# A change to a kernel

A Trainium2 kernel in raw Bass. Each change is traced through the code before it is run; then its result is given, and at the end why.

## The inputs

From the reference program:

~~~python
D_MODEL = 1024
BATCH = 1
SEQ = 256
DEPTH = 1
N_META = 16
D_MIX = 2 * D_MODEL
EPS = 1e-6
HG_WIDTH = D_MIX // 2
HG_DK = 128
HG_HEADS = HG_WIDTH // 128
HG_DV = HG_WIDTH // HG_HEADS
HG_KEY = HG_HEADS * HG_DK
HG_CHUNK = 16
M2_WIDTH = D_MIX - HG_WIDTH
M2_HEADDIM = 64
M2_HEADS = M2_WIDTH // M2_HEADDIM
M2_STATE = 128
M2_GROUPS = 2
M2_HPG = M2_HEADS // M2_GROUPS
M2_GN = M2_GROUPS * M2_STATE
M2_XBC = M2_WIDTH + 2 * M2_GN
M2_CONV = 4
M2_CHUNK = 64
DT_MIN = 1e-3
DT_MAX = 1e-1
D_FF = 2816
FFN_CONV = 3
PROJ_SIZES = (HG_KEY, HG_KEY, HG_WIDTH, HG_WIDTH, M2_WIDTH, M2_XBC, M2_HEADS)
D_PROJ = sum(PROJ_SIZES)
PROJ_SPLITS = tuple(int(v) for v in np.cumsum(PROJ_SIZES)[:-1])
HEAD_DIM = 64
N_ATT_HEADS = 6
N_KV_GROUPS = 2
ATT_WIDTH = N_ATT_HEADS * HEAD_DIM
KV_WIDTH = N_KV_GROUPS * HEAD_DIM
N_IDX_HEADS = 8
IDX_DIM = 32
TOPK_MAX = 256
Q_BLOCK = 128
CONV_CHANNELS = 384
SHORT_CONV_K = 3
N_CROSS_HEADS = 4
CROSS_WIDTH = N_CROSS_HEADS * HEAD_DIM
MEM_LEN = 256
def setup_inputs(seed=0):
    out = dict(first_inputs(seed))
    for name, value in second_inputs(seed + 1).items():
        if name != "x":
            out[name + "_2"] = value
    return out
def setup_inputs(seed=0):
    import zlib
    import numpy as np
    out = dict(_drawn_inputs(seed))
    spreads = {}
    factors = {'hg_lb_logits': 6.203,
     'ffn_conv_b': 2.864,
     'b_gate_2': 8.0,
     'g_mem_2': 8.0,
     'g_ffn_2': 4.085,
     'g_final_2': 2.729}
    for name, (base, spread) in spreads.items():
        noise = np.random.default_rng([zlib.crc32(name.encode()), seed]).standard_normal(out[name].shape)
        drawn = base * np.exp(spread * noise) if base else spread * noise
        out[name] = jnp.asarray(drawn.astype(out[name].dtype))
    for name, factor in factors.items():
        out[name] = (out[name] * factor).astype(out[name].dtype)
    return out
~~~

## The kernel

This version passes the check below. Parts that the changes do not touch are left out, as marked.

~~~python
from contextlib import ExitStack
from dataclasses import dataclass
import numpy as np
P = 128
D = 1024
KD = D // P
META, SEQ = 16, 256
T1 = META + SEQ
T2 = SEQ
SKIP = META - 2
T1F = T1 - SKIP
FF = 2816
MF = FF // P
HEADS = 8
CHUNK = 16
NCH = T1 // CHUNK
WIN = 2 * CHUNK
M2H = 16
EPS = 1e-6
TOPK = 64
IDX_HEADS = 8
ROT_A, ROT_I = 8, 4
THETA = 500000.0
FILL = -3.0e38
TAKEN = -3.4e38
PENALTY = -1.0e30
NB = T2 // P
C_Q, C_F, C_I, C_G, C_Z, C_X, C_B, C_C, C_DT = 0, 1024, 2048, 3072, 4096, 5120, 6144, 6400, 6656
C2_Q, C2_K, C2_V, C2_QI, C2_KI, C2_WI, C2_BG, C2_CG, C2_U, C2_QC, C2_GATE = (
    0, 384, 512, 640, 896, 928, 936, 1320, 1704, 2088, 2344)
VEC_PARTS = [("norm1", 8), ("hg_norm", 8), ("m2_conv", 48), ("m2_conv_b", 12), ("m2_norm", 8), ("m2_d", 8),
             ("norm2", 8), ("final1", 8), ("f1_conv", 132), ("f1_conv_b", 44), ("lb", 16), ("b_gate", 24),
             ("short", 9), ("g_mix", 8), ("g_mem", 8), ("g_ffn", 8), ("f2_conv", 132), ("g_final", 8)]
VEC, NVEC = {}, 0
# ... lines 35 to 37 left out
CON_PARTS = [("ident", P), ("ones", T1), ("reset", 2 * T1), ("eps", 1),
             ("rot_a", P), ("rot_i", P), ("cos_a", T2), ("sin_a", T2), ("cos_i", T2), ("sin_i", T2)]
CON, NCON = {}, 0
# ... lines 41 to 44 left out
NRAW, NSPLIT, SLAB = 4, 3, 2048
NSQ = 3
STAT = 7
BLOCKS = [(0, T1, P), (T1, T1 - P, P), (2 * T1 - P, T1 - 2 * P, T1 - 2 * P)]
# ... lines 49 to 84 left out
def columns(w, c, n, k0=0, nk=KD):
    return w[k0 * P:(k0 + nk) * P, c:c + n].rearrange("(k p) n -> p k n", p=P)
def make_slabs(A):
    slabs = []
    def add(w, col, tiles, x, tokens, nk=KD, wk0=0, first=True, last=True):
        width = sum(m for _, _, m in tiles)
        c0, parts = 0, []
        for kind, arg, m in tiles:
            parts.append((kind, arg, c0, m))
            c0 += m
        slabs.append(Slab(len(slabs), nk, width, [(0, width, columns(w, col, width, wk0, nk), 0, P)],
                          x, tokens, parts, first, last))
    def pieces(tiles, x="g"):
        c0, ps, parts = 0, [], []
        for kind, arg, m, cols in tiles:
            for off, w, col in cols:
                ps.append((c0 + off, w, columns(A["w_in_2"], col, w), 0, P))
            parts.append((kind, arg, c0, m))
            c0 += m
        slabs.append(Slab(len(slabs), KD, c0, ps, x, T2, parts))
    add(A["w_in"], C_DT, [("dt", 0, M2H)], "n1", T1)
    for p in range(4):
        for kind, col in (("f", C_F), ("q", C_Q), ("v", C_I), ("g", C_G)):
# ... lines 108 to 110 left out
    for kind, q in (("z", 0), ("z", 1), ("x", 0), ("x", 1), ("a", 0), ("z", 2), ("x", 2), ("a", 1), ("z", 3),
                    ("x", 3), ("a", 2), ("a", 3)):
# ... lines 113 to 125 left out
            def q_tile(r):
                return "q2", r, P, [(0, 64, C2_Q + 64 * r), (64, 64, C2_Q + 64 * (3 + r))]
# ... lines 128 to 159 left out
def low_engine(n, half):
    return "vector" if n < 35 else "pool"
def plan(slabs):
    order, made = [], set()
    def put(*stage):
        order.append(stage)
        made.add(stage)
    background, held_back = [], []
    def later(stage, ticks=4):
        held_back.append([ticks, stage])
    def flush():
        while held_back:
            put(*held_back.pop(0)[1])
    def advance():
        for g in list(background):
            if next(g, "end") == "end":
                background.remove(g)
    def tick(steps):
        for h in list(held_back):
            h[0] -= 1
            if h[0] <= 0:
                held_back.remove(h)
                put(*h[1])
        for _ in range(steps):
            advance()
    def finish(*gens):
        for g in gens:
            while g in background:
                tick(1)
# ... lines 189 to 236 left out
    def norm_tile(name, k, parts=True, ticks=3):
        if parts:
            put("part", name, k)
        put("square", name, k)
        if k == (3 if name in ("s0", "s1") else KD - 1):
            later(("sum", name), ticks)
    def norm_finish(name):
        if ("sum", name) not in made:
            flush()
        put("fin", name)
    def after_xbc(m):
        for step in ("taps", "tanh", "out"):
            yield
            put("xbc_" + step, m)
        pads.remove(m)
    def after_z(m):
        yield
        put("z_silu", m)
    def after_ffn(tag, kind, m):
        yield
        put("f_taps", tag, kind, m)
        yield
        if kind == "gate":
            put("f_silu", tag, m)
            return
        put("f_mul", tag, m)
        yield
        put("f_high", tag, m)
        yield
        put("f_low", tag, m)
# ... lines 267 to 272 left out
        if kind in ("q2", "qi", "k", "ki") and len(ropes) >= 4 and ropes[len(ropes) - 4] not in made:
# ... lines 274 to 290 left out
        elif kind in ("q2", "qi", "k", "ki"):
# ... lines 292 to 319 left out
    def q_silu(p):
        yield
        put("q_tanh", p)
        yield
        put("q_silu", p)
# ... lines 325 to 366 left out
    def hg_pair(p):
        for j in range(2):
            yield from hg_head(2 * p + j)
    def hg_parts():
        while ("head_norm", HEADS - 1) not in made:
            yield
        for h in range(HEADS):
            put("mixA", h)
            yield
# ... lines 376 to 395 left out
    def m2_scores():
        while ("head_norm", HEADS - 1) not in made:
            yield
        for g in range(2):
            while ("xbc_out", 8 + g) not in made or ("xbc_out", 10 + g) not in made:
                yield
            for _ in range(2):
                yield
            put("cb", g)
            yield
    def m2_heads():
        def ready(h):
            m = h // 2
            return ("xbc_out", m) in made and ("cb", m // 4) in made and ("z_silu", m) in made
        head, differences, outputs = 0, None, None
        while head < M2H or differences is not None or outputs is not None:
            new = head if head < M2H and ready(head) else None
            if new is None and differences is None and outputs is None:
                yield
                continue
            if new is not None:
                put("m_spread", new)
            if outputs is not None and outputs % 2 == 0:
                put("m_xcopy", outputs // 2)
            if differences is not None:
                put("m_exp", differences)
            yield
            if new is not None:
                put("m_seg", new)
                if new % 2 == 0:
                    put("m_xturn", new // 2)
            if differences is not None:
                put("m_decay", differences)
            yield
            if outputs is not None:
                put("m_out", outputs)
                if outputs % 2:
                    background.append(m2_tile(outputs // 2))
                    yield
                    if outputs % 8 == 7:
                        yield
                        yield
                        yield
            yield
            outputs, differences = differences, new
# ... lines 441 to 456 left out
    def mem_norm():
        for k in range(KD):
            norm_tile("m", k, ticks=12)
            for _ in range(5):
                yield
        while ("sum", "m") not in made:
            yield
        norm_finish("m")
    def between():
        norm_finish("f")
        put("final1", 0)
        for k in range(KD):
            if k + 1 < KD:
                put("final1", k + 1)
            norm_tile("g", k, ticks=50)
            yield
# ... lines 473 to 490 left out
    def attend(*units):
        active, waiting, since = [], list(units), 4
        while active or waiting:
            if waiting and since >= 4:
                active.append(waiting.pop(0))
                since = 0
            for u in list(active):
                if next(u, "end") == "end":
                    active.remove(u)
            since += 1
            yield
# ... lines 502 to 553 left out
    for kind, q in (("x", 0), ("x", 1), ("a", 0), ("z", 2), ("x", 2), ("a", 1), ("z", 3), ("x", 3), ("a", 2), ("a", 3)):
        while kind in "zx" and q >= 2 and ("m_gate", 2 * q - 3) not in made:
# ... lines 556 to 594 left out
def signals(slabs):
    def of(stage):
        kind, at = stage[0], stage[1:]
# ... lines 598 to 625 left out
            return {"turn_p": 1, "turn_a": int(at[3] == 1)}
        if kind == "a_values":
            return {"value_p": 1, "y_h": int(at[2] == 1), "y_l": int(at[2] == 1)}
        return {
            "part": {"xh": 1, "xl": 1}, "sum": {"sum": 1}, "fin": {"fin": 2},
            "xbc_taps": {"xtap": 3}, "xbc_tanh": {"xth": 1}, "xbc_out": {"xout": 1}, "z_silu": {"zth": 1, "zout": 1},
            "f_taps": {"f_tap": 2}, "f_silu": {"f_sg": 1}, "f_mul": {"f_av": 1}, "f_high": {"f_h": 1}, "f_low": {"f_l": 1},
            "q_tanh": {"qth": 1}, "q_silu": {"qout": 1}, "g_silu": {"gth": 1, "gout": 1},
            "head_scores": {"head_p": 2, "head_a": 1}, "head_mask": {"head_v": 5, "head_a": 3},
            "head_keys": {"head_p": 1, "head_a": 1}, "head_update": {"head_p": 2}, "head_end": {"head_a": 2},
            "head_sum": {"head_sum": 1}, "head_root": {"mean_a": 2}, "head_norm": {"norm_v": 2},
            "mixA": {"mix_ah": 1, "mix_al": 1}, "cb": {"cb_p": 1, "cb_v": 2, "cb_g": 3},
            "m_spread": {"m_spread": 1}, "m_xcopy": {"m_xcopy": 2}, "m_exp": {"m_exp": 2}, "m_seg": {"m_seg": 3},
            "m_xturn": {"m_xturn": 1}, "m_decay": {"m_decay": 3}, "m_out": {"m_out": 1}, "m_gate": {"m_gate": 1, "m_mul": 1},
            "mixB": {"mix_bv": 1, "mix_bh": 1, "mix_bl": 1}, "second_start": {"cpad": 1},
            "final1": {"final1": 1}, "rotate": {"rot_p": 1, "rot_v": 3}, "turn_wi": {"wi_p": 1, "wi_v": 1},
            "turn_v": {"vt_p": 1, "vt_a": 1}, "turn_vm": {"vt_p": 1, "vt_a": 1},
            "index": {"ix_p": 1, "ix_a": 1, "ix_v": 1}, "index_mask": {"ix_g": 1}, "topk": {"top_v": 2},
            "penalty": {"pen_v": 1, "pen_g": 1}, "a_logits": {"log_p": 1}, "a_max": {"max_v": 2}, "a_exp": {"exp_a": 1},
            "a_scale": {"scale_v": 2}, "store": {"final_v": 1},
        }.get(kind, {})
    return of
class Engine:
    def __init__(self, engine):
        self.e, self.passed = engine, {}
    def wait_ge(self, sem, value):
        if value > self.passed.get(sem.name, 0):
            self.e.wait_ge(sem, value)
            self.passed[sem.name] = value
def build_program(nc, A, out):
    from concourse import mybir
    F, R, I32 = mybir.dt.float32, mybir.dt.float32r, mybir.dt.int32
    ALU, ACT, AX = mybir.AluOpType, mybir.ActivationFunctionType, mybir.AxisListType
    MUL, ADD, SUB, MAX, MIN = ALU.mult, ALU.add, ALU.subtract, ALU.max, ALU.min
    ctx = ExitStack()
    with ctx:
        top = [(nc.sbuf_base + 63) // 64 * 64]
        LIMIT = nc.sbuf_top - 64
        def place(name, shape, dt, cursor):
            t = nc.alloc_sbuf_tensor_at(name, list(shape), dt, offset=cursor[0])
            cursor[0] += (int(np.prod(shape[1:])) * 4 + 63) // 64 * 64
            assert cursor[0] <= LIMIT, (name, cursor[0], LIMIT)
            return t
        def keep(name, shape, dt=F):
            return place(name, shape, dt, top)
# ... lines 671 to 677 left out
        H = keep("H", [P, KD, T1])
        XH, XL = keep("XH", [P, KD, T1], R), keep("XL", [P, KD, T1], R)
        SQ = keep("SQ", [P, NSQ, T1])
        ACC = keep("ACC", [P, T1])
# ... lines 682 to 686 left out
        def con_(name, w, rows=P):
            return con[0:rows, CON[name]:CON[name] + w]
        def vcol(name, i):
            return vec[:, VEC[name] + i:VEC[name] + i + 1]
# ... lines 691 to 694 left out
        banks = [ctx.enter_context(nc.psum_tensor(f"bank{i}", [P, 512], F)) for i in range(8)]
# ... lines 696 to 712 left out
        MAH, MAL = place("MAH", [P, 8, T1], R, cur), place("MAL", [P, 8, T1], R, cur)
        MBH, MBL = place("MBH", [P, 8, T1], R, cur), place("MBL", [P, 8, T1], R, cur)
        Z_ = place("m2_Z", [P, 4, T1], F, cur)
# ... lines 716 to 720 left out
        BC = place("m2_BC", [P, 4, T1], F, cur)
        CBW = T1 + 144 + 16
        CBT = place("m2_CBT", [P, 2, CBW], F, cur)
        dtT = place("m2_dtT", [P, 3 * M2H], F, cur)
        nacT = place("m2_nacT", [P, 3 * M2H], F, cur)
        DT = [place(f"m2_dt{i}", [M2H, T1], F, cur) for i in range(4)]
        ac_mid = place("m2_ac_mid", [M2H, T1], R, cur)
        ac_parts, pick = place("m2_ac_parts", [80, T1], R, cur), place("m2_pick", [80, M2H], R, cur)
        over = [phase]
        SEG = [place(f"m2_SEG{i}", [P, CBW], F, c) for i, c in enumerate((over, cur))]
        MT = [place(f"m2_MT{i}", [P, CBW], F, c) for i, c in enumerate((over, cur))]
        XTOK = place("m2_XTOK", [P, 3 * P], F, over)
        X_ = place("m2_X", [P, 4, T1], F, over)
        Y_ = place("m2_Y", [P, 4, T1], F, over)
# ... lines 735 to 737 left out
        AH, AL = place("AH", [P, MF, T2], R, cur), place("AL", [P, MF, T2], R, cur)
        fcv = place("ff_cv", [P, 4, T2], F, cur)
        MEMR = place("MEMR", [P, KD, T2], F, cur)
        MEMH, MEML = place("MEMH", [P, KD, T2], R, cur), place("MEML", [P, KD, T2], R, cur)
        mem_rstd = place("mem_rstd", [P, T2], F, cur)
        MACC = place("mem_acc", [P, T2], F, cur)
        MSQ = place("mem_sq", [P, T2], F, cur)
# ... lines 745 to 764 left out
        PT = place("PT", [P, 2, 4 * P], F, cur)
        CG = place("CG", [P, 3, T2], F, cur)
# ... lines 767 to 770 left out
        YAH, YAL = place("YAH", [P, 3, T2], R, cur), place("YAL", [P, 3, T2], R, cur)
        YCH, YCL = place("YCH", [P, 3, T2], R, cur), place("YCL", [P, 3, T2], R, cur)
        YMH, YML = place("YMH", [P, 2, T2], R, cur), place("YML", [P, 2, T2], R, cur)
        G2 = place("G2", [P, 24, T2], F, cur)
        cur = [phase]
        MG = place("MG", [P, KD, T2], F, cur)
        MGH, MGL = place("MGH", [P, KD, T2], R, cur), place("MGL", [P, KD, T2], R, cur)
        assert cur[0] <= temps_end
        def con2_(name, w):
            return con2[:, CON[name] - NCON1:CON[name] - NCON1 + w]
# ... lines 781 to 788 left out
        S = {name: ctx.enter_context(nc.semaphore(name)) for name in total}
        L = {name: ctx.enter_context(nc.semaphore("landed_" + name))
             for name in ("vec", "h0", "h1", "con", "mask", "heads", "mem", "con2", "out", *("raw%d" % i for i in range(NRAW)))}
        S["lb_v"], S["lb_a"], S["zeros"] = (ctx.enter_context(nc.semaphore(n)) for n in ("lb_v", "lb_a", "zeros"))
        def at(name, *stage, back=0):
            return S[name], value[(name, *stage)] - back
# ... lines 795 to 808 left out
        def evicted(kind, arg):
            return at("evict", "read", *tile_of[kind, arg])
        def lowered(n, half):
            return at("low_" + low_engine(n, half), "low", n, half)
        def tile_done(n, i):
            return at("tile", "mm", n, i, slabs[n].nk - 1)
        def view(t, s):
            return t[:, 0:s.nk * s.width].rearrange("p (k n) -> p k n", k=s.nk)
        def half_of(s, half):
            middle, end = (s.nk + 1) // 2 * s.width, s.nk * s.width
            return slice(0, middle) if half == 0 else slice(middle, end)
        OPERANDS = {"n1": (XH, XL, 0), "mixA": (MAH, MAL, SKIP), "mixB": (MBH, MBL, SKIP), "n2": (XH, XL, 0),
# ... lines 821 to 840 left out
        NORMS = {"n1": (T1, "norm1", ACC, D, rstd, STAT, None), "s0": (T1, None, ACC, 4 * P, rg, STAT, "n1"),
# ... lines 842 to 845 left out
        def norm_source(name, k):
            if name == "n1":
                return H[:, k, :]
            if name == "n2":
                return H[:, k, SKIP:]
            if name == "m":
                return MEMR[:, k, :]
            if name[0] == "s":
                return Y_[:, k, :]
            return H2[k]
        def norm_ready(name, k):
            if name == "n1":
                return L["h%d" % (k // 4)], 16
            if name == "m":
                return L["mem"], 16
            if name == "g":
                return at("final1", "final1", k)
            if name[0] == "s":
                return at("m_mul", "m_gate", 4 * int(name[1]) + k)
            return evicted({"n2": "ob", "f": "down1", "h": "wo", "o": "down2"}[name], k)
        def norm_last(name):
            return 3 if name[0] == "s" else KD - 1
        def adder(name):
            return "add_g" if name == "g" else "add_m" if name == "m" else "add_v"
        IN_BANKS = {"n2": (4, 5), "f": (4, STAT), "h": (4, STAT), "o": (4, STAT), "m": (5, 6)}
        def square_to(name, k):
            T, acc = NORMS[name][0], NORMS[name][2]
            if k == 0:
                return acc[:, 0:T]
            if name in IN_BANKS and k < KD - 1:
                return banks[IN_BANKS[name][k % 2]][:, 0:T]
            return MSQ[:, 0:T] if name == "m" else SQ[:, k % NSQ, 0:T]
        def square_free(name, k):
            ring = 2 if name in IN_BANKS else NSQ
            if k - ring >= 1 and not (name in IN_BANKS and k == KD - 1):
                return at(adder(name), "square", name, k - ring)
            before = NORMS[name][6]
            return at("sum", "sum", before) if before else None
        def hg_half(t, j):
            return t[:, j * T1:(j + 1) * T1]
        def chunks(t):
            return t.rearrange("p (c s) -> p c s", s=CHUNK)
        def padded(t):
            return t.rearrange("p (c s) -> p c s", s=WIN)[:, :, 0:CHUNK]
        def head_parts(h):
            p, j = divmod(h, 2)
            return p, j, kend[:, j * WP:(j + 1) * WP], v_[:, j * WP:(j + 1) * WP], qdec[p % 2][:, j * T1:(j + 1) * T1]
        def seg_halves(t):
            return t[:, 0:416], t[0:16, 416:432]
        def conv_at(kind, m):
            g, col = int(kind[-1]), m + (MF if kind[:-1] == "val" else 0)
            return g, col, "f%d_conv" % g
        def conv_shift(g, k):
            if g == 1:
                return slice(0, T2), slice(T1F - T2 - 2 + k, T1F - 2 + k)
            return slice(2 - k, T2), slice(0, T2 - 2 + k)
        def ffn_bank(g, what, m):
            return banks[bank_of[tile_of["%s%d" % (what, g), m]]]
        def bank_free(n, i):
            kind, arg = slabs[n].tiles[i][:2]
            if kind[:-1] == "gate":
                return at("f_av", "f_mul", int(kind[-1]), arg)
            if kind[:-1] == "val":
                return at("f_l", "f_low", int(kind[-1]), arg)
            if kind in ("mg1", "mg2"):
                return at("mg_v" if kind == "mg1" else "mg_l", "read", n, i)
            return at("evict", "read", n, i)
        def rope_to(kind, arg):
            return kiT[:] if kind == "ki" else kT[:] if kind == "k" else (qiT if kind == "qi" else qT)[:, arg, :]
        def unit_parts(kind, r, e, n):
            half = slice(64 * e, 64 * e + 64)
            if kind == "s":
                return half, qT[half, r, n * P:(n + 1) * P], kT[half, 0:(n + 1) * P], (n + 1) * P
            return half, qcT[half, r, n * P:(n + 1) * P], kmT[half, r, :], T2
        MUL_HALF = 0.5
# ... lines 921 to 943 left out
        def tensor_program(engine):
            pe = Engine(engine)
            def mm(o, lhsT, rhs, start, stop):
                return engine.matmul(o, lhsT, rhs, start=start, stop=stop, skip_group_check=True)
            stat_free = None
            for stage in order:
# ... lines 950 to 1004 left out
                elif kind == "head_scores":
# ... lines 1006 to 1022 left out
                    if h:
                        pe.wait_ge(*at("head_v", "head_out", h - 1, 3))
                    for T in range(4):
                        ins = engine.transpose(banks[4][:, T * P:(T + 1) * P], base_v[:, T * P:(T + 1) * P], ident)
                    ins.then_inc(S["head_p"])
                elif kind == "head_keys":
                    h = a[0]
                    base_k = head_parts(h)[2]
                    pe.wait_ge(*at("head_v", "head_mask", h, back=2))
                    for T in range(4):
                        ins = engine.transpose(banks[3][:, T * P:(T + 1) * P], base_k[:, T * P:(T + 1) * P], ident)
# ... lines 1034 to 1045 left out
                elif kind == "head_out" and a[1] >= 2:
# ... lines 1047 to 1050 left out
                    if s_ == 0:
                        if h:
                            pe.wait_ge(*at("mean_a", "head_mean", h - 1, back=(h - 1) % 2))
                        else:
                            pe.wait_ge(*at("dt_v", "dt", 6))
                        pe.wait_ge(*at("head_a", "head_mask", h))
                        pe.wait_ge(*at("head_v", "head_mask", h, back=1))
                    mm(banks[STAT][:, oc], vtok[j][0:rows, s_ * P:(s_ + 1) * P], score[j][0:rows, oc], s_ == 0, False)
                    for r in range(2 * s_, min(2 * s_ + 2, 9)):
                        if r:
                            end = min((r + 1) * WIN, T1)
                            need = min(2 * s_, 7)
                            pe.wait_ge(*at("head_v", "head_out", h, need // 2, back=1 - need % 2))
                            ins = mm(banks[STAT][:, r * WIN:end], state[:, r - 1, :], queries[:, r * WIN:end], False, True)
                            if r == 8:
                                ins.then_inc(S["head_p"])
                elif kind == "head_sum":
                    pe.wait_ge(*at("head_a", "head_end", a[0]))
                    mm(banks[STAT][:, 0:T1], ones[:, 0:P], SQ[:, a[0] % NSQ, 0:T1], True, True).then_inc(S["head_sum"])
                elif kind == "cb":
                    g = a[0]
                    pe.wait_ge(*at("xout", "xbc_out", 8 + g))
                    pe.wait_ge(*at("xout", "xbc_out", 10 + g))
                    if g == 0:
                        pe.wait_ge(*at("mean_a", "head_mean", HEADS - 1, back=1))
                    else:
                        pe.wait_ge(*at("cb_v", "cb", 0))
                    for jt, (c0, w, rows) in enumerate(BLOCKS):
                        ins = mm(banks[STAT][0:rows, c0:c0 + w], BC[:, g, jt * P:jt * P + rows], BC[:, 2 + g, jt * P:jt * P + w],
                                 jt == 0, True)
                    ins.then_inc(S["cb_p"])
                elif kind == "m_spread":
                    h = a[0]
                    pe.wait_ge(*at("dt_v", "dt", 6))
                    if h:
                        pe.wait_ge(*at("m_seg", "m_seg", h - 1))
                    else:
                        pe.wait_ge(*at("head_v", "head_out", HEADS - 1, 3))
                    pe.wait_ge(*at("dt_a", "dt", 8))
                    pe.wait_ge(*at("dt_v", "dt", 8))
                    mm(banks[4][:, 0:T1], pick[:, h:h + 1].to_broadcast([80, P]), ac_parts[:], True, True
                       ).then_inc(S["m_spread"])
                elif kind == "m_xturn":
                    m = a[0]
                    pe.wait_ge(*at("xout", "xbc_out", m))
                    if m:
                        pe.wait_ge(*at("m_xcopy", "m_xcopy", m - 1))
                    for jt, (c0, w, rows) in enumerate(BLOCKS):
                        ins = engine.transpose(banks[3][0:rows, jt * P:(jt + 1) * P], X_[:, m % 4, jt * P:jt * P + rows], ident)
                    ins.then_inc(S["m_xturn"])
                elif kind == "m_out":
                    h = a[0]
                    e, M = h % 2, MT[h % 2]
                    pe.wait_ge(*at("m_decay", "m_decay", h))
                    pe.wait_ge(*at("m_xcopy", "m_xcopy", h // 2))
                    if h >= 2:
                        pe.wait_ge(*at("m_gate", "m_gate", h // 2 - 1))
                    for jt, (c0, w, rows) in enumerate(BLOCKS):
                        ins = mm(banks[5][64 * e:64 * e + 64, jt * P:T1], XTOK[0:rows, jt * P + 64 * e:jt * P + 64 * e + 64],
                                 M[0:rows, c0:c0 + w], jt == 0, jt == 2)
                    ins.then_inc(S["m_out"])
                elif kind == "rotate":
                    name, arg = a
# ... lines 1114 to 1194 left out
        def scalar_program(engine):
            act = Engine(engine)
            def fn(o, i, func, scale=1.0, bias=0.0):
                return engine.activation(o, i, func, bias=bias, scale=scale)
# ... lines 1199 to 1204 left out
            for stage in order:
# ... lines 1206 to 1317 left out
                elif kind == "head_mask":
# ... lines 1319 to 1323 left out
                    for row, col in ((0, CHUNK), (64, 48)):
                        fn(score[j][row:row + CHUNK, 0:256].rearrange("p (t q) -> p t q", q=64)[:, :, col:col + CHUNK],
                           banks[5][row:row + CHUNK, P:3 * P].rearrange("p (t q) -> p t q", q=64)[:, :, col:col + CHUNK],
                           ACT.Copy).then_inc(S["head_a"])
                elif kind == "head_keys":
                    h = a[0]
                    act.wait_ge(*at("head_p", *stage))
                    fn(ktok[h % 2][:], banks[3][:, :], ACT.Copy).then_inc(S["head_a"])
                elif kind == "head_end":
                    h = a[0]
                    act.wait_ge(*at("head_p", "head_out", h, 6))
                    fn(O_all[:, h, :], banks[STAT][:, 0:T1], ACT.Copy).then_inc(S["head_a"])
                    if h >= NSQ:
                        act.wait_ge(*at("norm_v", "head_norm", h - NSQ, back=1))
# ... lines 1338 to 1340 left out
                elif kind == "head_mean":
# ... lines 1342 to 1344 left out
                    if h % 2 == 0:
                        fn(r, banks[STAT][:, 0:T1], ACT.Copy).then_inc(S["mean_a"])
                    else:
                        fn(r, banks[STAT][:, 0:T1], ACT.Ln, scale=1.0 / P, bias=eps).then_inc(S["mean_a"])
                        act.wait_ge(*at("mean_a", "head_mean", h - 1))
                        fn(before, before, ACT.Ln, scale=1.0 / P, bias=eps).then_inc(S["mean_a"])
                elif kind == "head_root":
                    h = a[0]
                    r, before = SQ[:, h % NSQ, :], SQ[:, (h - 1) % NSQ, :]
                    act.wait_ge(*at("mean_a", "head_mean", h))
                    fn(before, before, ACT.Exp, scale=-0.5).then_inc(S["mean_a"])
                    fn(r, r, ACT.Exp, scale=-0.5).then_inc(S["mean_a"])
                elif kind == "mixA":
                    h = a[0]
                    act.wait_ge(*at("norm_v", "head_norm", HEADS - 1))
                    act.wait_ge(*at("head_p", "head_out", HEADS - 1, 6))
                    fn(MAH[:, h, :], O_all[:, h, :], ACT.Copy).then_inc(S["mix_ah"])
                elif kind == "xbc_tanh":
                    j = xbc_turn[a[0]] % 2
# ... lines 1364 to 1371 left out
                elif kind == "dt" and a[0] == 0:
# ... lines 1373 to 1375 left out
                    act.wait_ge(*at("dt_a", *stage, back=1))
                    fn(e[:], e[:], ACT.Exp, scale=-1.0).then_inc(S["dt_a"])
                elif kind == "dt" and a[0] == 4:
                    act.wait_ge(L["heads"], 16)
                    fn(heads16[:, 2:3], heads16[:, 1:2], ACT.Exp).then_inc(S["dt_a"])
                elif kind == "dt" and a[0] == 7:
                    act.wait_ge(*at("dt_v", "dt", 4))
                    act.wait_ge(S["zeros"], 9)
                    act.wait_ge(L["con"], 16)
                    fn(ac_parts[0:M2H, :], DT[1][:], ACT.Copy).then_inc(S["dt_a"])
                    for r in (0, 32, 64):
                        fn(pick[r:r + M2H, :], con[r:r + M2H, CON["ident"] + r:CON["ident"] + r + M2H], ACT.Copy
                           ).then_inc(S["dt_a"])
                    act.wait_ge(*at("dt_v", *stage))
                    fn(ac_mid[:], DT[2][:], ACT.Copy).then_inc(S["dt_a"])
                elif kind == "dt" and a[0] == 8:
                    act.wait_ge(*at("dt_a", "dt", 7))
                    fn(ac_parts[32:32 + M2H, :], ac_mid[:].bitcast(F), ACT.Copy).then_inc(S["dt_a"])
                elif kind == "m_xcopy":
                    m = a[0]
                    act.wait_ge(*at("m_xturn", "m_xturn", m))
                    if m:
                        act.wait_ge(*at("m_out", "m_out", 2 * m - 1))
                    fn(XTOK[:, 0:2 * P], banks[3][:, 0:2 * P], ACT.Copy).then_inc(S["m_xcopy"])
                    fn(XTOK[0:16, 2 * P:3 * P], banks[3][0:16, 2 * P:3 * P], ACT.Copy).then_inc(S["m_xcopy"])
                elif kind == "m_exp":
                    h = a[0]
                    act.wait_ge(*at("m_seg", "m_seg", h))
                    for part in seg_halves(SEG[h % 2]):
                        fn(part, part, ACT.Exp).then_inc(S["m_exp"])
                elif kind == "mixB":
                    k = a[0]
                    act.wait_ge(*at("mix_bv", *stage))
                    fn(MBH[:, k, 0:T1], Y_[:, k % 4, :], ACT.Copy).then_inc(S["mix_bh"])
                elif kind == "ffn_start":
                    act.wait_ge(*tile_done(last_of["mixB"], 1))
                    engine.dma_start(MEMR[:], A["memT"].rearrange("(k p) t -> p k t", p=P)).then_inc(L["mem"], 16)
                elif kind == "f_silu":
                    g, m = a
                    u = ffn_turn["gate%d" % g, m]
                    act.wait_ge(*at("f_tap", "f_taps", g, "gate", m))
                    fn(ffn_bank(g, "gate", m)[:, 0:T2], fcv[:, u % 4, :], ACT.Silu).then_inc(S["f_sg"])
                elif kind == "f_high":
                    g, m = a
                    act.wait_ge(*at("f_av", "f_mul", g, m))
                    if g == 2 and m == 0:
                        act.wait_ge(*tile_done(last_of["act1.16"], 1))
                    fn(AH[:, m, :], ffn_bank(g, "val", m)[:, 0:T2], ACT.Copy).then_inc(S["f_h"])
                elif kind == "second_start":
                    act.wait_ge(*tile_done(last_of["act1.16"], 1))
                    engine.dma_start(con2[:], A["con"][:, NCON1:NCON]).then_inc(L["con2"], 16)
                elif kind in ("turn_v", "turn_vm"):
                    act.wait_ge(*at("vt_p", kind))
                    if kind == "turn_v":
                        fn(vtok2[:].rearrange("p n c -> p (n c)"), banks[STAT][:, 0:NB * P], ACT.Copy).then_inc(S["vt_a"])
                    else:
                        fn(vmtok[:].rearrange("p n c -> p (n c)"), banks[STAT][:, 0:NB * 2 * P], ACT.Copy).then_inc(S["vt_a"])
                elif kind == "index":
                    n, q = a
# ... lines 1435 to 1437 left out
                elif kind == "a_exp":
# ... lines 1439 to 1444 left out
                    engine.activation(lg, lg, ACT.Exp, bias=soft[:, i, 1:2],
                                      scale=64 ** -0.5, accum_out=soft[:, i, 2:3]).then_inc(S["exp_a"])
                elif kind == "a_turn" and a[3] == 1:
                    name, r, e, n = a
                    w = 3 * P if name == "s" else 4 * P
                    act.wait_ge(*at("turn_p", *stage))
                    if (name, r) != ("s", 0):
                        act.wait_ge(*at("value_p", "a_values", *((name, r - 1) if r else ("s", 2)), e))
                    fn(PT[:, e, 0:w], banks[5][:, 0:w], ACT.Copy).then_inc(S["turn_a"])
                elif kind == "a_values" and a[2] == 1:
                    name, r, e = a
                    act.wait_ge(*at("value_p", *stage))
                    fn((YAH if name == "s" else YMH)[:, r, 0:T2], banks[6][:, 0:T2], ACT.Copy).then_inc(S["y_h"])
        def vector_program(engine):
            v = Engine(engine)
            def tt(o, x, y, op):
                return engine.tensor_tensor(o, x, y, op)
            def ts(o, x, s1, op0, s2=None, op1=None):
                return engine.tensor_scalar(o, x, s1, None, op0) if op1 is None else engine.tensor_scalar(o, x, s1, s2, op0, op1)
            def stt(o, x, s1, y, op0, op1):
                return engine.scalar_tensor_tensor(out=o, in0=x, scalar=s1, in1=y, op0=op0, op1=op1)
            la, lb_ = vec[:, VEC["lb"]:VEC["lb"] + 8], vec[:, VEC["lb"] + 8:VEC["lb"] + 16]
# ... lines 1467 to 1481 left out
            for stage in order:
# ... lines 1483 to 1563 left out
                elif kind == "head_mask":
# ... lines 1565 to 1570 left out
                    if h >= 2:
                        v.wait_ge(*at("head_p", "head_out", h - 2, 6))
                    engine.copy_predicated(score[j][:, 0:256], chunk_mask[:, 0:256], banks[6][:, 0:256]).then_inc(S["head_v"])
                    engine.copy_predicated(score[j][0:CHUNK, 256:T1], chunk_mask[0:CHUNK, 256:T1],
                                           banks[6][0:CHUNK, 256:T1]).then_inc(S["head_v"])
                    v.wait_ge(*at("gate_v", "gates", p, 5))
                    keys_a = base_k[:, 0:512].rearrange("p (r s) -> p r s", s=2 * WIN)[:, :, 0:CHUNK]
                    tt(keys_a, keys_a, ndecay[:, :, 1:2].to_broadcast([P, 8, CHUNK]), MUL).then_inc(S["head_v"])
                    queries_b = queries[:, 0:256].rearrange("p (r s) -> p r s", s=WIN)[:, :, CHUNK:WIN]
                    tt(queries_b, queries_b, ndecay[:, :, 0:1].to_broadcast([P, 8, CHUNK]), MUL).then_inc(S["head_v"])
                    tt(small[:, 16 + 8 * j:24 + 8 * j].rearrange("p (r o) -> p r o", o=1), ndecay[:, :, 0:1],
                       ndecay[:, :, 1:2], MUL).then_inc(S["head_v"])
                elif kind == "head_out" and a[1] < 4:
                    h, T = a
                    for c in range(2):
# ... lines 1586 to 1588 left out
                        if n == 0:
                            if h:
                                v.wait_ge(*at("head_p", "head_out", h - 1, 6))
                            engine.tensor_copy(state[:, 0, :], u).then_inc(S["head_v"])
                        else:
                            if n == 1:
                                v.wait_ge(*at("head_v", "head_mask", h))
                            v.wait_ge(*at("head_v", "head_out", h, (n - 1) // 2, back=1 - (n - 1) % 2))
                            stt(state[:, n, :], state[:, n - 1, :], small[:, 16 + 8 * (h % 2) + n:17 + 8 * (h % 2) + n], u,
                                MUL, ADD).then_inc(S["head_v"])
                elif kind == "head_norm":
                    n = a[0]
                    v.wait_ge(*at("mean_a", "head_root", n | 1, back=1 - n % 2))
                    v.wait_ge(*at("head_a", "head_end", n, back=1))
                    stt(O_all[:, n, :], O_all[:, n, :], vcol("hg_norm", n), SQ[:, n % NSQ, :], MUL, MUL).then_inc(S["norm_v"])
                    v.wait_ge(*at("norm_v", *stage, back=1))
                    v.wait_ge(*at("gout", "g_silu", n))
# ... lines 1606 to 1619 left out
                elif kind == "xbc_out":
# ... lines 1621 to 1623 left out
                    if 4 <= m < 8:
                        v.wait_ge(*at("m_gate", "m_gate", m - 4))
                    dest = BC[:, m - 8, :] if m >= 8 else X_[:, m % 4, :]
                    stt(dest, mth[:, j, :], 1.0, mcv[:, j, :], ADD, MUL).then_inc(S["xout"])
                elif kind == "z_silu":
                    Z = Z_[:, a[0] % 4, :]
                    v.wait_ge(*at("zth", *stage))
                    stt(Z, zth[:], 1.0, Z, ADD, MUL).then_inc(S["zout"])
                elif kind == "dt":
                    dt_step(v, a[0], tt, ts, stt)
                elif kind == "cb":
                    g = a[0]
                    v.wait_ge(*at("cb_p", *stage))
                    for to, part in zip(seg_halves(CBT[:, g, :]), seg_halves(banks[STAT])):
                        engine.tensor_copy(to, part).then_inc(S["cb_v"])
                elif kind == "m_seg":
                    h = a[0]
                    v.wait_ge(*at("m_spread", "m_spread", h))
                    v.wait_ge(*at("dt_v", "dt", 6))
                    if h >= 2:
                        v.wait_ge(*at("m_decay", "m_decay", h - 2))
                    for jt, (c0, w, rows) in enumerate(BLOCKS):
                        ts(SEG[h % 2][0:rows, c0:c0 + w], banks[4][0:rows, jt * P:T1],
                           nacT[0:rows, 16 * jt + h:16 * jt + h + 1], ADD, 0.0, MIN).then_inc(S["m_seg"])
                elif kind == "m_decay":
                    h = a[0]
                    g, M = h // 8, MT[h % 2]
                    v.wait_ge(*at("m_exp", "m_exp", h))
                    v.wait_ge(*at("cb_g", "cb", g))
                    if h >= 2:
                        v.wait_ge(*at("m_out", "m_out", h - 2))
                    for jt, (c0, w, rows) in enumerate(BLOCKS):
                        stt(M[0:rows, c0:c0 + w], SEG[h % 2][0:rows, c0:c0 + w], dtT[0:rows, 16 * jt + h:16 * jt + h + 1],
                            CBT[0:rows, g, c0:c0 + w], MUL, MUL).then_inc(S["m_decay"])
                elif kind == "m_gate":
                    m = a[0]
                    v.wait_ge(*at("m_out", "m_out", 2 * m + 1))
                    if m >= 4:
                        v.wait_ge(*at("mix_bl", "mixB", m - 4))
                    stt(Y_[:, m % 4, :], X_[:, m % 4, :], vcol("m2_d", m), banks[5][:, 0:T1], MUL, ADD).then_inc(S["m_gate"])
                elif kind == "mixB":
                    k = a[0]
                    Y = Y_[:, k % 4, :]
                    v.wait_ge(*at("fin", "fin", "s%d" % (k // 4)))
                    v.wait_ge(*at("m_mul", "m_gate", k))
                    stt(Y, Y, vcol("m2_norm", k), rg[:], MUL, MUL).then_inc(S["mix_bv"])
                    v.wait_ge(*at("mix_bh", *stage))
                    tt(MBL[:, k, 0:T1], Y, MBH[:, k, 0:T1].bitcast(F), SUB).then_inc(S["mix_bl"])
# ... lines 1672 to 1693 left out
                elif kind == "final1":
                    k = a[0]
                    v.wait_ge(*at("fin", "fin", "f"))
                    stt(H2[k], H2[k], vcol("final1", k), banks[5][:, 0:T2], MUL, MUL).then_inc(S["final1"])
                elif kind == "rotate":
                    name, arg = a
# ... lines 1700 to 1710 left out
                elif kind == "turn_wi":
                    v.wait_ge(*at("wi_p", "turn_wi"))
                    ts(wiT[:], banks[STAT][:, 0:NB * IDX_HEADS], (IDX_HEADS * 32) ** -0.5, MUL).then_inc(S["wi_v"])
                elif kind == "index":
                    n, q = a
# ... lines 1716 to 1719 left out
                    if q == 0:
                        ts(o, r, w, MUL).then_inc(S["ix_v"])
                    else:
                        v.wait_ge(*at("ix_v", "index", n, q - 1))
# ... lines 1724 to 1919 left out
        def rope_read(v, kind, arg, bank, factor, tt):
            turn = rope_turn[kind, arg]
            if turn >= 4:
                v.wait_ge(*at("rot_v", "rotate", *rope_nth[turn - 4]))
            tt(rraw[:, turn % 4, :], bank, factor, MUL).then_inc(S["evict"])
# ... lines 1925 to 1962 left out
                    engine.tensor_tensor(Y_[:, m % 4, :], Y_[:, m % 4, :], Z_[:, m % 4, :], MUL).then_inc(S["m_mul"])
# ... lines 1964 to 1982 left out
def kernel(**inputs):
# ... lines 1984 to 1987 left out
    def rows(x):
        return np.reshape(x, (-1, P)).T
# ... lines 1990 to 2006 left out
    for n, v in laid.items():
        v = np.ascontiguousarray(v)
        arrays[f"in_{n}"] = v
        aps[n] = nc.dram_tensor(f"in_{n}", v.shape, mybir.dt.from_np(v.dtype), kind="ExternalInput").ap()
    out = nc.dram_tensor("out_T", (D, T2), mybir.dt.float32, kind="ExternalOutput").ap()
# ... lines 2012 to 2015 left out
~~~

## The check

Each version is built for the chip and then run in the instruction-level simulator with its race detector on. The run must end, and the outputs must be finite and agree with the reference within bounds. A version can fail by a data race, a semaphore race, a deadlock, NaN or inf, wrong values, a read of memory that it has not written, or a refusal by the build. The simulator fills memory that was never written with NaN and refuses most reads of bytes that still belong to an earlier tile.

## Change 1, to the kernel above

~~~diff
--- before.py
+++ after.py
@@ -418,14 +418,12 @@
             if outputs is not None and outputs % 2 == 0:
                 put("m_xcopy", outputs // 2)
             if differences is not None:
-                put("m_exp", differences)
+                put("m_decay", differences)
             yield
             if new is not None:
-                put("m_seg", new)
+                put("m_exp", new)
                 if new % 2 == 0:
                     put("m_xturn", new // 2)
-            if differences is not None:
-                put("m_decay", differences)
             yield
             if outputs is not None:
                 put("m_out", outputs)
@@ -635,8 +633,8 @@
             "head_keys": {"head_p": 1, "head_a": 1}, "head_update": {"head_p": 2}, "head_end": {"head_a": 2},
             "head_sum": {"head_sum": 1}, "head_root": {"mean_a": 2}, "head_norm": {"norm_v": 2},
             "mixA": {"mix_ah": 1, "mix_al": 1}, "cb": {"cb_p": 1, "cb_v": 2, "cb_g": 3},
-            "m_spread": {"m_spread": 1}, "m_xcopy": {"m_xcopy": 2}, "m_exp": {"m_exp": 2}, "m_seg": {"m_seg": 3},
-            "m_xturn": {"m_xturn": 1}, "m_decay": {"m_decay": 3}, "m_out": {"m_out": 1}, "m_gate": {"m_gate": 1, "m_mul": 1},
+            "m_spread": {"m_spread": 1}, "m_xcopy": {"m_xcopy": 2}, "m_exp": {"m_exp": 3},
+            "m_xturn": {"m_xturn": 1}, "m_decay": {"m_decay": 2}, "m_out": {"m_out": 1}, "m_gate": {"m_gate": 1, "m_mul": 1},
             "mixB": {"mix_bv": 1, "mix_bh": 1, "mix_bl": 1}, "second_start": {"cpad": 1},
             "final1": {"final1": 1}, "rotate": {"rot_p": 1, "rot_v": 3}, "turn_wi": {"wi_p": 1, "wi_v": 1},
             "turn_v": {"vt_p": 1, "vt_a": 1}, "turn_vm": {"vt_p": 1, "vt_a": 1},
@@ -1082,13 +1080,15 @@
                 elif kind == "m_spread":
                     h = a[0]
                     pe.wait_ge(*at("dt_v", "dt", 6))
-                    if h:
-                        pe.wait_ge(*at("m_seg", "m_seg", h - 1))
+                    if h >= 2:
+                        pe.wait_ge(*at("m_exp", "m_exp", h - 2))
+                    elif h:
+                        pe.wait_ge(*at("head_v", "head_mask", HEADS - 1, back=3))
                     else:
                         pe.wait_ge(*at("head_v", "head_out", HEADS - 1, 3))
                     pe.wait_ge(*at("dt_a", "dt", 8))
                     pe.wait_ge(*at("dt_v", "dt", 8))
-                    mm(banks[4][:, 0:T1], pick[:, h:h + 1].to_broadcast([80, P]), ac_parts[:], True, True
+                    mm(banks[4 + 2 * (h % 2)][:, 0:T1], pick[:, h:h + 1].to_broadcast([80, P]), ac_parts[:], True, True
                        ).then_inc(S["m_spread"])
                 elif kind == "m_xturn":
                     m = a[0]
@@ -1391,18 +1391,15 @@
                 elif kind == "dt" and a[0] == 8:
                     act.wait_ge(*at("dt_a", "dt", 7))
                     fn(ac_parts[32:32 + M2H, :], ac_mid[:].bitcast(F), ACT.Copy).then_inc(S["dt_a"])
-                elif kind == "m_xcopy":
-                    m = a[0]
-                    act.wait_ge(*at("m_xturn", "m_xturn", m))
-                    if m:
-                        act.wait_ge(*at("m_out", "m_out", 2 * m - 1))
-                    fn(XTOK[:, 0:2 * P], banks[3][:, 0:2 * P], ACT.Copy).then_inc(S["m_xcopy"])
-                    fn(XTOK[0:16, 2 * P:3 * P], banks[3][0:16, 2 * P:3 * P], ACT.Copy).then_inc(S["m_xcopy"])
                 elif kind == "m_exp":
                     h = a[0]
-                    act.wait_ge(*at("m_seg", "m_seg", h))
-                    for part in seg_halves(SEG[h % 2]):
-                        fn(part, part, ACT.Exp).then_inc(S["m_exp"])
+                    act.wait_ge(*at("m_spread", "m_spread", h))
+                    act.wait_ge(*at("dt_v", "dt", 6))
+                    if h >= 2:
+                        act.wait_ge(*at("m_decay", "m_decay", h - 2))
+                    for jt, (c0, w, rows) in enumerate(BLOCKS):
+                        fn(SEG[h % 2][0:rows, c0:c0 + w], banks[4 + 2 * (h % 2)][0:rows, jt * P:T1], ACT.Exp,
+                           bias=nacT[0:rows, 16 * jt + h:16 * jt + h + 1]).then_inc(S["m_exp"])
                 elif kind == "mixB":
                     k = a[0]
                     act.wait_ge(*at("mix_bv", *stage))
@@ -1636,15 +1633,17 @@
                     v.wait_ge(*at("cb_p", *stage))
                     for to, part in zip(seg_halves(CBT[:, g, :]), seg_halves(banks[STAT])):
                         engine.tensor_copy(to, part).then_inc(S["cb_v"])
-                elif kind == "m_seg":
-                    h = a[0]
-                    v.wait_ge(*at("m_spread", "m_spread", h))
+                elif kind == "m_xcopy":
+                    m = a[0]
+                    v.wait_ge(*at("m_xturn", "m_xturn", m))
                     v.wait_ge(*at("dt_v", "dt", 6))
-                    if h >= 2:
-                        v.wait_ge(*at("m_decay", "m_decay", h - 2))
-                    for jt, (c0, w, rows) in enumerate(BLOCKS):
-                        ts(SEG[h % 2][0:rows, c0:c0 + w], banks[4][0:rows, jt * P:T1],
-                           nacT[0:rows, 16 * jt + h:16 * jt + h + 1], ADD, 0.0, MIN).then_inc(S["m_seg"])
+                    if m:
+                        v.wait_ge(*at("m_out", "m_out", 2 * m - 1))
+                    steps = dtT[:].rearrange("p (t h o) -> p t h o", h=M2H, o=1)[:, :, 2 * m:2 * m + 2, :]
+                    for rows, jt, nt in ((P, 0, 2), (16, 2, 1)):
+                        to, of = (x[0:rows, jt * P:(jt + nt) * P].rearrange("p (t e c) -> p t e c", e=2, c=64)
+                                  for x in (XTOK, banks[3]))
+                        tt(to, of, steps[0:rows, jt:jt + nt].to_broadcast([rows, nt, 2, 64]), MUL).then_inc(S["m_xcopy"])
                 elif kind == "m_decay":
                     h = a[0]
                     g, M = h // 8, MT[h % 2]
@@ -1652,9 +1651,8 @@
                     v.wait_ge(*at("cb_g", "cb", g))
                     if h >= 2:
                         v.wait_ge(*at("m_out", "m_out", h - 2))
-                    for jt, (c0, w, rows) in enumerate(BLOCKS):
-                        stt(M[0:rows, c0:c0 + w], SEG[h % 2][0:rows, c0:c0 + w], dtT[0:rows, 16 * jt + h:16 * jt + h + 1],
-                            CBT[0:rows, g, c0:c0 + w], MUL, MUL).then_inc(S["m_decay"])
+                    for to, decays, products in zip(seg_halves(M), seg_halves(SEG[h % 2]), seg_halves(CBT[:, g, :])):
+                        stt(to, decays, 1.0, products, MIN, MUL).then_inc(S["m_decay"])
                 elif kind == "m_gate":
                     m = a[0]
                     v.wait_ge(*at("m_out", "m_out", 2 * m + 1))
~~~

### Trace

1. The hunks, in order.
 - Plan: `m_seg` goes. `m_decay` moves to the first slot of a trip and `m_exp` of the new head to the second.
 - Signals: `m_exp` 3, `m_decay` 2, `m_seg` removed.
 - PE `m_spread`: bank 4 for even heads, bank 6 for odd, with new waits.
 - ACT: `m_xcopy` removed. `m_exp` reads PSUM with bias `nacT` and writes SEG in three blocks.
 - DVE: `m_seg` is replaced by `m_xcopy`, which scales bank 3 by `dtT` into XTOK.
 - DVE `m_decay`: `min(SEG, 1) * CBT` over two halves.

2. Plan, by hand. Trip t has new = t, differences = t-1, outputs = t-2.
 - Trip 0: spread 0, exp 0, xturn 0.
 - Trip 1: spread 1, decay 0, exp 1.
 - Trip 2: spread 2, xcopy 0, decay 1, exp 2, xturn 1, out 0.
 - Trip 3: spread 3, decay 2, exp 3, out 1, then `m2_tile(0)`.
 - Trip 4: spread 4, xcopy 1, decay 3, exp 4, xturn 2, out 2.
 - Trip 16: xcopy 7, decay 15, out 14. Trip 17: out 15.

 Every head gets each stage once. A stall (`new` None) only drains the older heads.

3. Does any wait point at a later stage?
 - spread h waits on exp h-2, one trip back or more.
 - exp h waits on spread h (same trip, earlier slot) and decay h-2 (trip h-1).
 - decay h (trip h+1) waits on exp h (trip h) and out h-2 (trip h).
 - xcopy m (trip 2m+2) waits on xturn m (trip 2m) and out 2m-1 (trip 2m+1).
 - out h (trip h+2) waits on decay h and on xcopy h//2, both placed earlier.

 The wait of out 2 on `m_gate` 0 matters most: `m2_tile(0)` is appended after out 1, and several yields pass before decay 4, the first DVE stage that needs out 2. The body of `m2_tile` is left out. The distance shrinks by one slot, with five yields from the append (two in trip 3, three in trip 4). No cycle appears in the printed lines.

4. Semaphore counts. `m_exp` increments once for each of three BLOCKS and the table says 3. `m_decay` increments for each of two halves, 2. `m_xcopy` runs `((P, 0, 2), (16, 2, 1))`, two increments, matching the unchanged 2. Each of the three is incremented by one engine only. No printed line still names `m_seg`.

5. Bank 6 at spread 1: can it overwrite scores still being read? The wait is `at("head_v", "head_mask", HEADS - 1, back=3)`, 5-3 = 2 increments into the stage, so both `copy_predicated` reads of bank 6 are done. PE has also passed `head_v` for `head_out` 7,3 before spread 0, and `head_a` for `head_mask` 7 before the head's output. After that, spread 3 waits for all three increments of exp 1. The next printed user of bank 6 is norm "m", whose input loads only after the `mixB` matmuls, hence after exp 15. `bank_of` is left out, so the projection banks cannot be read off here.

6. PSUM collisions. The PSUM page makes two engines in one bank and quadrant an error. While ACT reads bank 4 for head 2, PE may write bank 6 for head 3. Bank 4 is next written by spread 4, which waits on exp 2. Bank 3: PE writes xturn 1 after xcopy 0, and DVE reads after xturn. Bank 5 keeps its out/gate pair. All three pairs are ordered.

7. SEG reuse. exp 2 writes SEG[0] after `m_decay` 0 at its full count, and decay 0 read SEG[0] after exp 0's three increments. The written area is columns 0:272 and 272:416 on 128 rows, then 416:432 on 16 rows. `seg_halves` reads 0:416 on all rows and 416:432 on 16, exactly the same bytes. MT gets those same halves and PE reads the three blocks from them.

8. First writers changed engine: SEG[0] and XTOK lie over the earlier phase at `over = [phase]`. Could ACT's first write to SEG[0] meet a DVE `head_norm` access? `mixA` 0 on ACT waits for `norm_v` of `head_norm` 7, and `hg_parts` places it before `m2_scores` has yielded its way to `cb`. `m2_heads` needs `cb`, so exp 0 follows. PE work is covered by the `m_spread` wait. For XTOK, DVE writes xcopy 0 after decay 0 has waited on exp 0, which covers earlier ACT instructions, and after xturn 0. The exact tensors beneath are in left-out lines.

9. XTOK reuse. xcopy 1 waits for out 1, the last reader of pair 0. out 2 waits for xcopy 1. No overlap remains.

10. Operands. `dtT` has 48 columns, viewed as t=3, h=16, o=1. `steps` for m=7 takes heads 14 and 15. The broadcast shapes are [128,2,2,64] and [16,1,2,64], and the XTOK and bank-3 views agree: 256 and 128 columns. Three free dimensions fit the three 3-D patterns the Trainium skill's DVE scalar-operand page gives for this layout, if the partition is counted apart as the SBUF page's start/channel description suggests. One input is PSUM, which DVE permits. ACT takes a [rows,1] SBUF bias and may read PSUM. Start partitions are all 0.

11. Readiness of `dtT` and `nacT`: both new readers wait on `dt_v` of `dt` 6, the same value that guarded the removed `m_seg`. The old `m_decay` read `dtT` behind that same wait on DVE. `dt_step` is left out.

12. Arithmetic. Formerly M = exp(min(s,0)) * dt_j * CB. Now M = min(exp(s),1) * CB and token row j of XTOK carries dt_j for head 2m+e in columns 64e to 64e+63. The sum over j is unchanged, and `m_gate` uses the unscaled `X_`.

13. Overflow: s is positive for entries above the causal side, and 127 steps of decay may exceed 88, so exp may give inf in SEG. The stt applies MIN with 1.0 before MUL, so inf becomes 1 before it meets CBT; no inf times zero arises. exp of a finite number gives no NaN. The inf stays in SEG only, and the check as stated asks for finite outputs.

14. Weighing. No certain fault was found. The riskiest new access is the odd-head spread into bank 6, closed by the `head_mask` wait and by `pe.wait_ge(*at("m_exp", "m_exp", h - 2))`. What remains is the possible inf in SEG, absorbed by MIN, and unseen bank assignments. The forecast is a pass.

Verdict before the run: it passes the check (chance of passing: 83 in 100).

### Result

The version produced NaN or inf.

~~~text
NonfiniteError: dt.float32@bank4_set:[[512, 128], [1, 272]]_acted has 8 nonfinite elements, 0.022977941176470586%
~~~

## Trying a fix

Step 13 found it but excused it. The message's `bank4_set`, 128 by 272, is an even head's `BLOCKS[0]`; `acted` is ACT's exp, 8 of 34816 infinite before MIN. Exp of a nonpositive input stays finite: `-Abs(s)` equals s where causal, and `CBT` must already zero the rest.

~~~diff
--- before.py
+++ after.py
@@ -634,5 +634,5 @@
             "head_sum": {"head_sum": 1}, "head_root": {"mean_a": 2}, "head_norm": {"norm_v": 2},
             "mixA": {"mix_ah": 1, "mix_al": 1}, "cb": {"cb_p": 1, "cb_v": 2, "cb_g": 3},
-            "m_spread": {"m_spread": 1}, "m_xcopy": {"m_xcopy": 2}, "m_exp": {"m_exp": 3},
+            "m_spread": {"m_spread": 1}, "m_xcopy": {"m_xcopy": 2}, "m_exp": {"m_exp": 5},
             "m_xturn": {"m_xturn": 1}, "m_decay": {"m_decay": 2}, "m_out": {"m_out": 1}, "m_gate": {"m_gate": 1, "m_mul": 1},
             "mixB": {"mix_bv": 1, "mix_bh": 1, "mix_bl": 1}, "second_start": {"cpad": 1},
@@ -1399,6 +1399,9 @@
                         act.wait_ge(*at("m_decay", "m_decay", h - 2))
                     for jt, (c0, w, rows) in enumerate(BLOCKS):
-                        fn(SEG[h % 2][0:rows, c0:c0 + w], banks[4 + 2 * (h % 2)][0:rows, jt * P:T1], ACT.Exp,
+                        fn(SEG[h % 2][0:rows, c0:c0 + w], banks[4 + 2 * (h % 2)][0:rows, jt * P:T1], ACT.Abs,
                            bias=nacT[0:rows, 16 * jt + h:16 * jt + h + 1]).then_inc(S["m_exp"])
+                    act.wait_ge(*at("m_exp", "m_exp", h, back=2))
+                    for part in seg_halves(SEG[h % 2]):
+                        fn(part, part, ACT.Exp, scale=-1.0).then_inc(S["m_exp"])
                 elif kind == "mixB":
                     k = a[0]
~~~

Exp now sees only nonpositive values, so every result lies between 0 and 1. Three Abs increments and two Exp increments make the new count of 5, and `back=2` orders the in-place pass after all three blocks. Both cover the same bytes. The risks are whether `Abs` is accepted by the build and simulator, that the mask in `CBT` is in left-out lines, and whether the inf hid a race over the phase area. A pass is likely. Chance of passing: 82 in 100.

The patched version passed the check.

The run confirms that the build and simulator accept `ACT.Abs` and that count 5 with `back=2` holds; the patched version was not run on a chip. It cures the fault. That `CBT` zeroes the non-causal entries was inferred from left-out lines, and the agreeing outputs support it. The single ACT pass is given up, `MIN` with 1.0 is now redundant, and the spread's wait on `m_exp` h-2 covers two Exp increments that no longer read the bank.

## Why change 1 failed

The deciding rule comes from the message: a nonfinite result of an ACT instruction fails, even where a later instruction would absorb it. Before the change, DVE's `ADD, 0.0, MIN` clamped the exponent before ACT took `Exp`.

On a chip (not run), if MIN of inf and 1.0 gives 1, the outputs stay finite and only the checker objects.

The trace in hindsight. Step 13 went wrong. It foresaw the event, "exp may give inf in SEG", then closed it with "the check as stated asks for finite outputs". The check also lists "NaN or inf" among the failures without confining it to outputs. Step 14 repeated the dismissal as "absorbed by MIN".

The order of the two operations showed the risk: the removed `m_seg` applied `0.0, MIN` before `Exp`, while the new `m_decay` applies `MIN` with 1.0 after it. The size of the exponents depends on `dt_step` and on inputs that are not printed, so the printed code shows that an inf is possible rather than certain; the fault deserved far more weight than a remark.

Step 12's equality, min(exp(s), 1) against exp(min(s, 0)), compares the final value and hides the intermediate. The patched version passed with the bank 6 spread and the scaling `m_xcopy` kept, so the run shows no fault in the parts that steps 5 and 10 examined.

To carry over. When a clamp is moved from before an exponential to after it, bound the exponential's raw result over every entry, masked ones included. Under a checker that rejects an inf on the way, a later MIN does not excuse it.
